# A change to a kernel

A Trainium2 kernel in raw Bass. Each change is traced through the code before it is run; then its result is given, and at the end why.

## The inputs

From the reference program:

~~~python
D_MODEL = 1024
BATCH = 1
SEQ = 256
DEPTH = 2
DEC_BATCH = 8
DEC_SEQ = 1
PAST_LEN = 2048
PAGE_SIZE = 128
N_RET_LAYERS = (DEPTH + 1) // 2
N_HG_LAYERS = DEPTH // 2
RET_HEADS = 4
RET_DK = D_MODEL // RET_HEADS
RET_DV = 2 * D_MODEL // RET_HEADS
RET_QK = RET_HEADS * RET_DK
RET_V = RET_HEADS * RET_DV
HG_EXPAND = 128
HG_HEADS = D_MODEL // HG_EXPAND
HG_DK = HG_EXPAND
HG_DV = D_MODEL // HG_HEADS
HG_W = HG_HEADS * HG_DK
D_FF = 2816
N_EXPERTS = 8
TOP_K = 2
D_FF_EXPERT = 3584
CHUNK = 64
ROPE_THETA = 10000.0
NORM_EPS = 1e-6
GN_EPS = 1e-5
kernel_name = "retnet_hgrn2_hybrid_moe_step"
F32 = jnp.float32
_drawn_inputs = setup_inputs
def setup_inputs(seed: int = 0) -> dict:
    key = jax.random.key(seed)
    ks = jax.random.split(key, 24)
    nrm = lambda k, shape, s: jax.random.normal(k, shape, F32) * s
    d = D_MODEL
    return {
        "x_prompt": nrm(ks[0], (BATCH, SEQ, d), 1.0),
        "x_sample": nrm(ks[1], (DEC_BATCH, DEC_SEQ, d), 1.0),
        "state_retention": nrm(ks[2], (N_RET_LAYERS, DEC_BATCH, RET_HEADS, RET_DK, RET_DV), 0.1),
        "state_hgrn": nrm(ks[3], (N_HG_LAYERS, DEC_BATCH, HG_HEADS, HG_DK, HG_DV), 0.5),
        "norm_mix_g": 1.0 + nrm(ks[4], (DEPTH, d), 0.02),
        "norm_ffn_g": 1.0 + nrm(ks[5], (DEPTH, d), 0.02),
        "final_norm_g": 1.0 + nrm(ks[6], (d,), 0.02),
        "ret_w_in": nrm(ks[7], (N_RET_LAYERS, d, 2 * RET_QK + 2 * RET_V), d ** -0.5),
        "ret_gn_g": 1.0 + nrm(ks[8], (N_RET_LAYERS, RET_V), 0.02),
        "ret_w_out": nrm(ks[9], (N_RET_LAYERS, RET_V, d), RET_V ** -0.5),
        "hg_w_in": nrm(ks[10], (N_HG_LAYERS, d, 4 * HG_W), d ** -0.5),
        "hg_lb_param": 1.0 + nrm(ks[11], (DEPTH, HG_W), 0.1),
        "hg_norm_g": 1.0 + nrm(ks[12], (N_HG_LAYERS, HG_HEADS * HG_DV), 0.02),
        "hg_w_out": nrm(ks[13], (N_HG_LAYERS, HG_HEADS * HG_DV, d), (HG_HEADS * HG_DV) ** -0.5),
        "ffn_w_gate": nrm(ks[14], (N_RET_LAYERS, d, D_FF), d ** -0.5),
        "ffn_w_up": nrm(ks[15], (N_RET_LAYERS, d, D_FF), d ** -0.5),
        "ffn_w_down": nrm(ks[16], (N_RET_LAYERS, D_FF, d), D_FF ** -0.5),
        "moe_router": nrm(ks[17], (N_HG_LAYERS, d, N_EXPERTS), d ** -0.5),
        "moe_w_gate": nrm(ks[18], (N_HG_LAYERS, N_EXPERTS, d, D_FF_EXPERT), d ** -0.5),
        "moe_w_up": nrm(ks[19], (N_HG_LAYERS, N_EXPERTS, d, D_FF_EXPERT), d ** -0.5),
        "moe_w_down": nrm(ks[20], (N_HG_LAYERS, N_EXPERTS, D_FF_EXPERT, d), D_FF_EXPERT ** -0.5),
    }
def setup_inputs(seed=0):
    import zlib
    import numpy as np
    out = dict(_drawn_inputs(seed))
    spreads = {}
    factors = {}
    for name, (base, spread) in spreads.items():
        noise = np.random.default_rng([zlib.crc32(name.encode()), seed]).standard_normal(out[name].shape)
        drawn = base * np.exp(spread * noise) if base else spread * noise
        out[name] = __import__('jax').numpy.asarray(drawn.astype(out[name].dtype))
    for name, factor in factors.items():
        out[name] = (out[name] * factor).astype(out[name].dtype)
    return out
~~~

## The kernel

This version passes the check below. Parts that the changes do not touch are left out, as marked.

~~~python
from contextlib import ExitStack
import numpy as np
import concourse.bass as bass
from concourse import mybir
ALU = mybir.AluOpType
ACT = mybir.ActivationFunctionType
F32 = mybir.dt.float32
F32R = mybir.dt.float32r
I32 = mybir.dt.int32
U32 = mybir.dt.uint32
AX = mybir.AxisListType
P = 128
D = 1024
KD = D // P
NP_ = 256
NS = 8
NT = NP_ + NS
PAST = 2048
RH, RDK, RDV = 4, 256, 512
# ... lines 20 to 22 left out
NE, FE = 8, 3584
C = 96
ROUNDS = -(-NT // C)
# ... lines 26 to 28 left out
PIECE = 4096
RING = 7
DRING = 3
N_SLOT = 3
HI_SLOT = 4
# ... lines 34 to 42 left out
HSLOTS = 3
AHEAD = 2
CONST = {}
# ... lines 46 to 49 left out
    CONST[_n] = (_at, _at + _w)
    _at += _w
NCONST = _at
FIRST = CONST["cos"][0]
def constants():
    c = np.zeros((P, NCONST), np.float32)
    def put(name, v):
        a, b = CONST[name]
        c[:v.shape[0], a:b] = v.reshape(v.shape[0], -1)
# ... lines 59 to 65 left out
    lg = np.log1p(-np.exp2(-5.0 - np.arange(RH)))
    s, t = np.arange(P)[:, None], np.arange(P)[None, :]
    scale = RDK ** -0.5
# ... lines 69 to 74 left out
    for st in range(2):
# ... lines 76 to 85 left out
    put("mean_gn", np.full((P, P), 1.0 / RDV, f))
    put("ones", np.ones((P, P), f))
    put("col_gn", np.broadcast_to(np.eye(8) / RDV, (P, 8, 8)).astype(f))
# ... lines 89 to 95 stand in the diff
    put("valid", va)
    put("reset", np.broadcast_to((np.arange(NP_) % CHUNK != 0), (P, NP_)).astype(f))
    lv = np.zeros((P, 7, P), f)
    for l in range(7):
        m = 1 << l
        lv[:, l] = (s // (2 * m) == t // (2 * m)) & (s % (2 * m) < m) & (t % (2 * m) >= m)
    put("lvl", lv)
    put("eps", np.broadcast_to(np.array([NEPS, GEPS]), (P, 2)).astype(f))
# ... lines 104 to 109 stand in the diff
PAIRS = NS * RH // 2
PAIR_TILE = [8 + 12 * p // 5 for p in range(PAIRS)]
# ... lines 112 to 122 left out
def fills():
    order = []
    add = order.append
# ... lines 126 to 131 left out
    def tile(kind, i):
        nonlocal n
        add(((kind, i), n % 4))
        n += 1
# ... lines 136 to 172 left out
        tile("wo", i)
# ... lines 174 to 178 left out
        tile("fd", i)
# ... lines 180 to 184 left out
    for t in range(16):
# ... lines 186 to 191 left out
        for p in products_after(t):
            for j in range(2 if p == 2 else 4):
                add(((("kt", j) if p == 1 else ("cr", j) if p == 2 else ("lv", max(p - 2, 0), j)), 4 + j))
        if t == 12:
# ... lines 196 to 214 stand in the diff
        assert name not in out
        out[name] = (b, count[b])
        count[b] += 1
    return out, count
def hybrid_step(nc, ins, outs):
    FILL, BANKS = fills()
    with ExitStack() as ctx:
        def sb(name, shape, dt=F32, scope=ctx):
            return scope.enter_context(nc.sbuf_tensor(name, shape, dt))
        def sem(name):
            return ctx.enter_context(nc.semaphore(name))
        cst = sb("cst", [P, NCONST])
        vec = sb("vec", [P, NVEC])
        lbt = sb("lbt", [P, 8, 8])
        small = sb("small", [P, 320])
        with ExitStack() as mixers:
            ring = sb("ring", [P, RING * PIECE], scope=mixers)
            x_mem = sb("xT", [P, KD * NT], scope=mixers)
            arena = sb("arena", [P, 14256], scope=mixers)
            h_mem = sb("hT", [P, KD * NT], scope=mixers)
            std = sb("std", [P, NT], scope=mixers)
            rstd = sb("rstd", [P, NT], scope=mixers)
# ... lines 237 to 256 left out
        earena = sb("expert_arena", [P, 9776])
        ps = ctx.enter_context(nc.psum_tensor("ps", [P, 8, 512], F32))
        def piece(s):
            return ring[:, s * PIECE:(s + 1) * PIECE]
        def cc(name):
            a, b = CONST[name]
            return cst[:, a:b]
        ident, ones = cc("ident"), cc("ones")
# ... lines 265 to 270 left out
        lvl = cc("lvl").bitcast(I32).rearrange("p (l m) -> p l m", l=7)
        eps_n, eps_g = cc("eps")[:, 0:1], cc("eps")[:, 1:2]
        def part(tensor, a, *shape):
            n = int(np.prod(shape))
            v = tensor[:, a:a + n]
            if len(shape) == 2:
                return v.rearrange("p (a b) -> p a b", a=shape[0])
            if len(shape) == 3:
                return v.rearrange("p (a b c) -> p a b c", a=shape[0], b=shape[1])
            return v
        xT = part(x_mem, 0, KD, NT)
        hT = part(h_mem, 0, KD, NT)
        scratch = (HI_SLOT + 1) * PIECE
# ... lines 284 to 320 left out
        hsq = part(arena, 2112, 8, NT)
        hk = part(arena, 4224, 8, NT)
        hgt = part(arena, 6336, 8, NT)
        bcum = part(arena, 8448, 8, NP_)
        i_tok = part(arena, 10496, 2, D)
# ... lines 326 to 332 stand in the diff
        osq = part(arena, 0, 8, NT)
# ... lines 334 to 344 stand in the diff
        y_out = cst[:, CONST["rowsel"][0]:CONST["rowsel"][1]]
        xe_hi = part(xe_parts, 0, 8, C)
        xe_lo = part(xe_parts, 8 * C, 8, C)
# ... lines 348 to 372 stand in the diff
        ya = part(ring, 0, 3, D)
        yb = part(ring, 3072, 3, D)
        yf = part(ring, 6144, 3, D)
# ... lines 376 to 391 left out
        squares = sem("squares")
        h_ready = sem("h_ready")
# ... lines 394 to 403 left out
        fw_lo_ok = sem("dense_weights_low")
        fw_used = sem("dense_weights_used")
# ... lines 406 to 412 stand in the diff
        unit_s = [sem(f"unit_state_in{j}") for j in range(UNITS)]
        unit_pe = sem("pair_multiplied")
# ... lines 415 to 424 left out
        hs_store = sem("hgrn_state_stored")
        hu_in = [sem(f"hunit_state_in{j}") for j in range(HUNITS)]
# ... lines 427 to 432 stand in the diff
        rows_ok = sem("output_rows_ready")
        sel_ok = sem("selection_ready")
        x_scattered = sem("x_rows_scattered")
        x_row_in = sem("expert_x_rows_in")
        xg_full = sem("gathered")
        xe_hi_ok = sem("expert_x_high")
        xe_ok = sem("expert_x_low")
# ... lines 440 to 446 left out
        w_used = sem("expert_weights_used")
# ... lines 448 to 451 left out
        all_stored = sem("all_y_stored")
# ... lines 453 to 457 left out
        def bank(name, parts=P):
            return ps[0:parts, FILL[name][0], :]
        def filled(eng, name):
            b, k = FILL[name]
            eng.wait_ge(bank_full[b], k + 1)
        def frees(ins, name):
            ins.then_inc(bank_free[FILL[name][0]], 1)
        def freed(eng, name):
            b, k = FILL[name]
            eng.wait_ge(bank_free[b], k + 1)
# ... lines 468 to 525 left out
        for a, kind in enumerate(("hf", "hq", "hi", "hg")):
# ... lines 527 to 590 left out
        def bank_t(z):
            return ps[:, 6 + z, 0:4 * C].rearrange("p (a s) -> p a s", a=4)
# ... lines 593 to 597 left out
        hg_pout = outs["hg_p"][0, 0].rearrange("h d e -> d h e")
# ... lines 599 to 602 left out
        def _(sp):
            sp.wait_ge(s_x, 32)
            for n, (name, loads) in enumerate(dense):
                if n >= DRING:
                    consumed(sp, LAST_BLOCK[dense[n - DRING][0]])
                for j, (src, k, w) in enumerate(loads):
                    dst = piece(n % DRING)[:, j * k * w:(j + 1) * k * w].rearrange("p (k n) -> p k n", k=k)
# ... lines 610 to 615 left out
            def reused(e, t):
# ... lines 617 to 619 left out
                sp.wait_ge(w_used, e * NHALF + (2 * prev + 2 + HSLOTS))
            def load_piece(e, t):
                kind, c, z = EXPERT[t]
                sp.dma_start(moe_dest(kind, c, t), moe_source(e, kind, c, z)).then_inc(moe_arrived[t % RING], 16)
            def load_rows(i):
                sp.dma_start(x_row[0:C, :], y_scr[bass.ds(i * C, C), :]).then_inc(x_row_in, 16)
            for t in range(EP):
                if t == X_AT:
# ... lines 628 to 634 stand in the diff
                    for j in range(2):
                        sp.wait_ge(hu_out[j], 16 * len(range(j, HH, HUNITS)))
                elif t < RING:
                    filled(sp, LAST_READ[MOE_SLOT[t]])
                    if MOE_SLOT[t] == N_SLOT:
                        sp.wait_ge(hu_out[2], 16 * len(range(2, HH, HUNITS)))
# ... lines 641 to 653 left out
            rounds = sp.value_load(nri[0:1, 0:1], min_val=1, max_val=ROUNDS)
# ... lines 655 to 659 left out
        def _(pool):
# ... lines 661 to 696 left out
            for h in range(HH):
                freed(pool, ("ib", 1, h))
# ... lines 699 to 706 stand in the diff
                for w in range(2):
                    pool.indirect_dma_start(y_scr[:, :], bass.IndirectOffsetOnAxis(ap=rowi[0:m, w, t:t + 1], axis=0),
                                            h_tok[0:m, t, :], None).then_inc(x_scattered, 16)
            pool.wait_ge(all_stored, 1)
# ... lines 711 to 717 left out
        def _(act):
            A = nc.scalar
            steps = [0]
            def link(i):
                steps[0] += 1
                i.then_inc(act_step, 1)
                act.wait_ge(act_step, steps[0])
            act.dma_start(x_in[:, 0:2, :], ins["x_prompt"][0].rearrange("(t p) d -> p t d", p=P)).then_inc(s_x, 16)
            act.dma_start(x_in[0:NS, 2, :], ins["x_sample"].rearrange("b s d -> (b s) d")).then_inc(s_x, 16)
            act.dma_start(cst[:, 0:FIRST], ins["consts"][:, 0:FIRST]).then_inc(s_c, 16)
            for src, r, n in ((ins["norm_mix_g"].rearrange("l (k p) -> (l k) p", p=P), VEC["mix"], 16),
                              (ins["norm_ffn_g"].rearrange("l (k p) -> (l k) p", p=P), VEC["ffn"], 16),
                              (ins["ret_gn_g"].rearrange("l (k p) -> (l k) p", p=P), VEC["gn"], 16),
                              (ins["hg_norm_g"].rearrange("l (k p) -> (l k) p", p=P), VEC["hgn"], 8),
# ... lines 732 to 747 stand in the diff
            def gain(n, c):
                for k in (2 * c, 2 * c + 1):
                    A.activation(h_full[:, k, :], xT[:, k, :], ACT.Copy,
                                 scale=vec[:, GAIN[n] + k:GAIN[n] + k + 1]).then_inc(x_gain_ok, 1)
            def split_norm(n, hi):
                gain(n, 3)
                for c in range(4):
                    act.wait_ge(h_full_ok, 4 * n + c + 1)
                    A.copy(hi[:, 2 * c:2 * c + 2, :], h_full[:, 2 * c:2 * c + 2, :]).then_inc(h_hi_ok, 1)
# ... lines 757 to 891 left out
            for t in range(16):
# ... lines 893 to 917 left out
                if t == 12:
# ... lines 919 to 922 left out
                    freed(act, ("itr", 8))
                    for j in range(2):
# ... lines 925 to 960 stand in the diff
            def high(i, g):
# ... lines 962 to 964 left out
                act.wait_ge(w_used, i * NHALF + (g + 1))
                A.copy(half_hi(g), half_raw(g)).then_inc(w_hi_ok, 1)
            def x_high(i, z):
                act.wait_ge(xg_full, i * 2 + (z + 1))
                A.copy(xe_hi[:, 4 * z:4 * z + 4, :], bank_t(1 - z)).then_inc(xe_hi_ok, 1)
            def hidden_high(i, c, z):
# ... lines 971 to 977 stand in the diff
                A.copy(y_out[0:C, :], ps[0:C, 4:6, :].rearrange("p a n -> p (a n)")).then_inc(y_free, 1)
                act.wait_ge(y_free, i + 1)
                act.dma_start(y_scr[bass.ds(i * C, C), :], y_out[0:C, :]).then_inc(y_store, 16)
            with act.Fori(0, rounds) as r:
                with act.Fori(0, NE) as e:
                    i = r * NE + e
                    for g in range(NHALF):
# ... lines 985 to 997 left out
                        if g == AFTER_T3:
                            hidden_high(i, 3, 0)
                            x_high(i + 1, 0)
                        if g == AFTER_XB:
# ... lines 1002 to 1008 stand in the diff
                A.activation(ysq[0:m, :], yf[0:m, t, :], ACT.Square, accum_out=fsum[0:m, t:t + 1]).then_inc(fin_sq, 1)
                act.wait_ge(fin_sq, t + 1)
                A.activation(fsum[0:m, t:t + 1], fsum[0:m, t:t + 1], ACT.Sqrt, bias=eps_n[0:m], scale=1.0 / D)\
                    .then_inc(fin_std, 1)
            for t in range(3):
# ... lines 1014 to 1016 left out
                else:
# ... lines 1018 to 1023 stand in the diff
                act.wait_ge(unit_out[s_], 16 * len(range(s_, NS * RH, UNITS)))
        @block.vector
        def _(dve):
            V = nc.vector
            steps = [0]
            def link(i):
                steps[0] += 1
                i.then_inc(dve_step, 1)
                dve.wait_ge(dve_step, steps[0])
# ... lines 1033 to 1045 left out
            def bounds():
                link(V.tensor_tensor(lbt[:, 0, :], a0, a1, ALU.max))
                link(V.tensor_tensor(lbt[:, 1, :], a0, lbt[:, 0, :], ALU.subtract))
                V.tensor_tensor(lbt[:, 2, :], a1, lbt[:, 0, :], ALU.subtract).then_inc(lb_in, 1)
# ... lines 1050 to 1052 left out
                link(V.tensor_tensor(lbt[:, 1, :], lbt[:, 1, :], lbt[:, 4, :], ALU.mult))
                link(V.tensor_tensor(lbt[:, 2, :], lbt[:, 2, :], lbt[:, 4, :], ALU.mult))
# ... lines 1055 to 1067 stand in the diff
                for c in range(5):
                    if c < 4:
# ... lines 1070 to 1095 left out
            def rotate(a):
                dst = qT if a < 4 else kT
# ... lines 1098 to 1222 left out
                    frees(V.tensor_tensor(xT[:, i, :], xT[:, i, :], bank(("fd", i))[:, 0:NT], ALU.add), ("fd", i))
# ... lines 1224 to 1247 left out
            def exponents(p):
# ... lines 1249 to 1251 left out
                L = lev[p % 2]
# ... lines 1253 to 1277 left out
            def operands(p):
                l = HG_LEVEL[p]
                dve.wait_ge(lev_exp, p)
                L = lev[p % 2]
# ... lines 1282 to 1288 left out
                else:
                    L = L.rearrange("p (h t) -> p h t", h=8)
# ... lines 1291 to 1365 left out
            V.reciprocal(rstd[0:8, :], std[0:8, :]).then_inc(r8_ok, 1)
            for h in range(HH + 1):
                if h < HH:
                    filled(dve, ("hrs", h))
                    frees(V.tensor_tensor(oH[:, h, :], oH[:, h, :], bank(("hrs", h))[:, 0:NT], ALU.mult), ("hrs", h))
                if h:
# ... lines 1372 to 1435 stand in the diff
                dve.wait_ge(xe_hi_ok, i * 2 + (z + 1))
                V.tensor_tensor(xe_lo[:, 4 * z:4 * z + 4, :], bank_t(1 - z), xe_hi[:, 4 * z:4 * z + 4, :].bitcast(F32),
                                ALU.subtract).then_inc(xe_ok, 1)
            def hidden_low(i, c, z):
# ... lines 1440 to 1447 stand in the diff
                    for g in range(NHALF):
                        dve.wait_ge(w_hi_ok, i * NHALF + (g + 1))
                        V.tensor_tensor(half_lo(g), half_raw(g), half_hi(g).bitcast(F32), ALU.subtract)\
                            .then_inc(w_lo_ok, 1)
                        if g in AFTER_U:
# ... lines 1453 to 1455 left out
                            dve.wait_ge(w_used, i * NHALF + (last_half("u", c) + 1 + HSLOTS))
# ... lines 1457 to 1462 left out
                        if g == AFTER_T3:
                            hidden_low(i, 3, 0)
# ... lines 1465 to 1470 stand in the diff
                    dve.wait_ge(ya_in[t], 32)
                    link(V.scalar_tensor_tensor(out=yf[0:m, t, :], in0=ya[0:m, t, :], scalar=wab[0:m, t, 0:1],
# ... lines 1473 to 1483 left out
        def _(pe):
            def claim(name):
                b, k = FILL[name]
                if k:
                    pe.wait_ge(bank_free[b], k)
            def close(ins, name):
                ins.then_inc(bank_full[FILL[name][0]], 1)
            def mm(out, lhsT, rhs, first=True, last=True):
                return nc.tensor.matmul(out, lhsT, rhs, start=first, stop=last)
# ... lines 1493 to 1503 left out
            close(i, ("xt", 4))
            pe.wait_ge(s_v, 80)
# ... lines 1506 to 1516 stand in the diff
                o = bank(name)[:, 0:NT]
                if k0 + base == 0:
# ... lines 1519 to 1706 left out
            def attention_product(p):
# ... lines 1708 to 1712 left out
                L = lev[p % 2].rearrange("p (h t) -> p h t", h=8)
                if p == 1:
                    L = lev[1].rearrange("p (n t) -> p n t", t=P)
# ... lines 1716 to 1727 left out
                else:
                    for j in range(4):
                        name = ("lv", max(p - 2, 0), j)
                        claim(name)
                        for a in range(4):
                            h, z = 2 * j + a // 2, a % 2
                            if p:
                                x, y = L[:, h, P * z:P * z + P], L[:, h, P * z:P * z + P]
                            else:
# ... lines 1737 to 1756 stand in the diff
                    freed(pe, ("lv", 7, j))
                freed(pe, ("cr", 0))
                freed(pe, ("cr", 1))
                for j in range(4):
                    claim(("ho", j))
                    for a in range(2):
                        h = 2 * j + a
                        o = bank(("ho", j))[:, 256 * a:256 * a + 256]
                        i0, i1 = i_tok[:, 0, P * h:P * h + P], i_tok[:, 1, P * h:P * h + P]
                        mm(o[:, 0:P], i0, att[:, h, 0, :])
                        mm(o[:, P:256], i0, cross[:, h, :], True, False)
                        i = mm(o[:, P:256], i1, att[:, h, 1, :], False, True)
                    close(i, ("ho", j))
# ... lines 1770 to 1775 left out
            for t in range(16):
# ... lines 1777 to 1782 left out
                    attention_product(p)
# ... lines 1784 to 1835 stand in the diff
                                            ident[0:C, 0:C])
                j.then_inc(xg_full, 1)
# ... lines 1838 to 1902 left out
def kernel(**inputs):
# ... lines 1904 to 1908 left out
    ins = {n: nc.dram_tensor("in_" + n, a.shape, mybir.dt.from_np(a.dtype), kind="ExternalInput").ap()
           for n, a in arrays.items()}
    outs = {n: nc.dram_tensor("out_" + n, s, F32, kind="ExternalOutput").ap() for n, s in OUTPUTS}
# ... lines 1912 to 1914 left out
~~~

## The check

Each version is built for the chip and then run in the instruction-level simulator with its race detector on. The run must end, and the outputs must be finite and agree with the reference within bounds. A version can fail by a data race, a semaphore race, a deadlock, NaN or inf, wrong values, a read of memory that it has not written, or a refusal by the build. The simulator fills memory that was never written with NaN and refuses most reads of bytes that still belong to an earlier tile.

## Change 1, to the kernel above

~~~diff
--- before.py
+++ after.py
@@ -89,7 +89,7 @@
     put("col_hg", np.broadcast_to(np.eye(8) / P, (P, 8, 8)).astype(f))
     put("rowsel", np.broadcast_to(np.eye(8)[:, :, None], (8, 8, P)).astype(f))
     put("ltri", (s < t).astype(f))
-    put("slot", np.broadcast_to(np.arange(C), (P, C)).astype(f))
+    put("slot", np.broadcast_to(np.arange(1, C + 1), (P, C)).astype(f))
     put("exp8", np.broadcast_to(np.arange(8), (P, 8)).astype(f))
     va = np.ones((P, 3), f)
     va[NS:, 2] = 0
@@ -104,6 +104,7 @@
     return c
 GAMMA = [float(np.float32(1.0 - 2.0 ** (-5 - h))) for h in range(RH)]
 GAIN = (0, 16, 8)
+GAIN3 = 24
 VEC = {"mix": 0, "ffn": 16, "gn": 32, "hgn": 48, "lb": 56}
 NVEC = 72
 QK_TILES = [[2 * h, 2 * h + 1, 8 + 2 * h, 9 + 2 * h] for h in range(RH)]
@@ -196,19 +197,23 @@
             for j in range(4):
                 add((("ho", j), 4 + j))
         if t == 13:
-            for j in range(2):
-                add((("hs", j), 2 + j))
             add((("hvar", 0), 4))
     for h in range(HH):
         add((("hrs", h), 4 + (h + 1) % 4))
     assert n % 4 == 0
     for i in range(8):
-        tile("hw", i)
-    add((("ms", 3), 7))
-    for j in range(12):
-        add((("tok", j), j % 6))
-    add((("lg", 0), 6))
-    add((("rk", 0), 7))
+        add((("hw", i), i % 3))
+        if i == 0:
+            add((("lg", 0), 7))
+            add((("ms", 3), 3))
+        if i in (0, 4):
+            for t in range(3):
+                add((("tok", t, i // 4), 4 + t))
+    add((("lgt", 0), 7))
+    add((("mst", 0), 3))
+    add((("hs", 0), 2))
+    add((("hs", 1), 0))
+    add((("rk", 0), 1))
     count = [0] * 8
     out = {}
     for name, b in order:
@@ -326,7 +331,6 @@
         cross = part(arena, 12544, 8, P)
         itmp = part(arena, 13568, 2, NT)
         lev = [part(ring, scratch + 2048 * j, 2048) for j in range(2)]
-        hs_out = part(ring, scratch, 8, P)
         hunit = [part(ring, a, NS, P) for a in (scratch + 4096, scratch + 5120, spare)]
         kd_tok = part(ring, scratch + 6144, 16, P)
         zeros = part(ring, scratch + 7168, 1, D)
@@ -334,11 +338,17 @@
         oH = hk
         fsmp = part(small, 64, 8, 8)
         tots = part(small, 128, 4, 8)
+        w_rt = part(small, 160, 8, 8)
+        w_pad = part(arena, 6336, 8, 32)
+        lg_row = arena[0:8, 6592:6592 + NT]
+        std_row = arena[0:1, 13568:13568 + NT]
         x_tok = part(earena, 0, 3, D)
         h_tok = part(earena, 3072, 3, D)
         gsel = part(earena, 6144, 3, C)
         act_g = part(earena, 6432, D)
         hide = part(earena, 7456, D)
+        hs_out = part(earena, 7456, 8, P)
+        g_row = cst[:, CONST["lvl"][0] - 128:CONST["lvl"][1]]
         frees_at = 9264
         gfin = cst[:, CONST["dmask"][0]:CONST["dmask"][1]]
         x_row = cst[:, CONST["lvl"][0] - 128:CONST["lvl"][1]]
@@ -348,25 +358,25 @@
         hide_hi = part(hide_parts, 0, 8, C)
         hide_lo = part(hide_parts, 8 * C, 8, C)
         RB = frees_at
-        w_rt = part(earena, RB, 8, 8)
+        reff = part(earena, RB, 3)
+        rstd_tok = part(earena, RB + 4, 3)
+        top2 = part(earena, RB + 8, 3, 2)
+        wsum = part(earena, RB + 16, 3)
+        wab = part(earena, RB + 20, 3, 2)
+        rounds_f = part(earena, RB + 28, 3)
+        nri = earena[:, RB + 32:RB + 33].bitcast(I32)
         lg = part(earena, RB + 64, 3, 8)
-        prb = part(earena, RB + 88, 3, 8)
         m8 = part(earena, RB + 112, 3, 8)
         ix = earena[:, RB + 136:RB + 160].bitcast(U32).rearrange("p (a b) -> p a b", a=3)
         ixf = part(earena, RB + 160, 3, 8)
-        oa = part(earena, RB + 184, 3, 8)
-        ob = part(earena, RB + 208, 3, 8)
+        oab = part(earena, RB + 184, 2, 3, 8)
         mm_ = part(earena, RB + 232, 3, 8)
         rk = part(earena, RB + 256, 4, 8)
-        r1 = part(earena, RB + 288, 3, 8)
-        reff = part(earena, RB + 312, 3)
-        wab = part(earena, RB + 440, 3, 4)
-        va = part(earena, RB + 452, 2, 3)
-        vt = part(earena, RB + 458, 2, 3)
-        rowf = part(earena, RB + 464, 2, 3)
-        rowi = earena[:, RB + 470:RB + 476].bitcast(U32).rearrange("p (a b) -> p a b", a=2)
-        nrf = part(earena, RB + 476, 4)
-        nri = earena[:, RB + 480:RB + 481].bitcast(I32)
+        r1 = part(earena, RB + 288, 2, 3, 8)
+        va = part(earena, RB + 336, 2, 3)
+        vt = part(earena, RB + 344, 2, 3)
+        rowf = part(earena, RB + 352, 2, 3)
+        rowi = earena[:, RB + 360:RB + 366].bitcast(U32).rearrange("p (a b) -> p a b", a=2)
         red3 = part(earena, RB + 484, 3)
         fsum = part(earena, RB + 488, 3)
         frs = part(earena, RB + 492, 3)
@@ -406,7 +416,8 @@
         x_gain_ok = sem("x_times_gain")
         o_hi_ok = sem("o_high")
         sq_summed = sem("squares_summed")
-        pad_ok = sem("pad_rows_cleared")
+        rt_ok = sem("router_times_gain")
+        h_tok_ok = sem("normed_rows_ready")
         e_in = sem("softmax_shifted")
         fin_in = sem("combined")
         s_store = sem("ret_state_stored")
@@ -427,6 +438,7 @@
         hu_decayed = sem("hunit_decayed")
         hu_out = [sem(f"hunit_stored{j}") for j in range(HUNITS)]
         rt_in = sem("router_loaded")
+        rows_in = sem("gain_rows_loaded")
         e_ok = sem("softmax_exp")
         mask_ok = sem("choice_ready")
         route_ok = sem("rounds_ready")
@@ -628,7 +640,6 @@
                     sp.wait_ge(x_scattered, 96)
                     load_rows(2)
                 if t < RING and MOE_SLOT[t] == HI_SLOT + 1:
-                    sp.wait_ge(hs_store, 16)
                     filled(sp, ("lv", 7, 3))
                 elif t < RING and MOE_SLOT[t] == HI_SLOT + 2:
                     filled(sp, ("hs", 1))
@@ -699,8 +710,11 @@
                 pool.dma_start(hg_out[h], hunit[h % HUNITS]).then_inc(hu_out[h % HUNITS], 16)
                 if h and h - 1 + HUNITS < HH:
                     load_h(h - 1 + HUNITS)
-            for j in range(6, 12):
-                freed(pool, ("tok", j))
+            pool.dma_start(w_rt, ins["moe_router"][0].rearrange("(k p) e -> p k e", p=P)).then_inc(rt_in, 16)
+            pool.dma_start(gfin, ins["final_norm_g"].partition_broadcast(P)).then_inc(rows_in, 16)
+            freed(pool, ("lv", 4, 3))
+            pool.dma_start(g_row, ins["norm_ffn_g"][1].partition_broadcast(P)).then_inc(rows_in, 16)
+            pool.wait_ge(h_tok_ok, 3)
             pool.wait_ge(rows_ok, 1)
             for t in range(3):
                 m = P if t < 2 else NS
@@ -732,16 +746,15 @@
                               (ins["hg_lb_param"].rearrange("l (k p) -> (l k) p", p=P), VEC["lb"], 16)):
                 act.dma_start(vrow[r:r + n, :], src).then_inc(s_v, 16)
             def norm(n):
-                kind = ("wo", "fd", "hw")[n - 1]
-                sq = hsq if n == 3 else hT
+                kind = ("wo", "fd")[n - 1]
                 if not n:
                     for j in range(6):
                         freed(act, ("xt", j))
                 for c in range(4):
                     if n:
                         freed(act, (kind, 2 * c + 1))
-                    A.activation(sq[:, 2 * c:2 * c + 2, :], xT[:, 2 * c:2 * c + 2, :], ACT.Square).then_inc(squares, 1)
-                    if n < 3 and c < 3:
+                    A.activation(hT[:, 2 * c:2 * c + 2, :], xT[:, 2 * c:2 * c + 2, :], ACT.Square).then_inc(squares, 1)
+                    if c < 3:
                         gain(n, c)
                 filled(act, ("ms", n))
                 frees(A.activation(std[:, :], bank(("ms", n))[:, 0:NT], ACT.Sqrt, bias=eps_n), ("ms", n))
@@ -925,36 +938,32 @@
                         freed(act, ("ho", 2 * j))
                         freed(act, ("ho", 2 * j + 1))
                         A.activation(osq[:, 4 * j:4 * j + 4, :], oH[:, 4 * j:4 * j + 4, :], ACT.Square).then_inc(sq_ok, 1)
-                if t == 13:
-                    for j in range(2):
-                        filled(act, ("hs", j))
-                        frees(A.copy(hs_out[:, 4 * j:4 * j + 4, :], bank(("hs", j)).rearrange("p (a t) -> p a t", a=4)),
-                              ("hs", j))
-                    freed(act, ("hs", 0))
-                    freed(act, ("hs", 1))
-                    act.dma_start(hg_pout, hs_out).then_inc(hs_store, 16)
             filled(act, ("hvar", 0))
             frees(A.activation(std[0:8, :], bank(("hvar", 0), 8)[:, 0:NT], ACT.Sqrt, bias=eps_n[0:8]), ("hvar", 0))
             for h in range(HH):
                 freed(act, ("hrs", h))
                 A.copy(oH_hi[:, h, :], oH[:, h, :]).then_inc(o_hi_ok, 1)
+            def x_rows(q):
+                for t in range(3):
+                    m = P if t < 2 else NS
+                    filled(act, ("tok", t, q))
+                    frees(A.copy(x_tok[0:m, t, 512 * q:512 * q + 512], bank(("tok", t, q), m)), ("tok", t, q))
             for i in range(8):
                 ahead(("hw", i))
-            act.wait_ge(hs_store, 16)
-            norm(3)
-            act.wait_ge(h_ready, 20)
-            act.dma_start(w_rt, ins["moe_router"][0].rearrange("(k p) e -> p k e", p=P)).then_inc(rt_in, 16)
-            act.dma_start(gfin, ins["final_norm_g"].partition_broadcast(P)).then_inc(rt_in, 16)
-            for j in range(12):
-                filled(act, ("tok", j))
-                src = bank(("tok", j))
-                dst, t, q = (x_tok, j // 2, j % 2) if j < 6 else (h_tok, (j - 6) // 2, j % 2)
-                m = P if t < 2 else NS
-                if j >= 6 and t == 2:
-                    act.wait_ge(pad_ok, 1)
-                frees(A.copy(dst[0:m, t, 512 * q:512 * q + 512], src[0:m, :]), ("tok", j))
-            act.wait_ge(e_in, 1)
-            A.activation(prb, prb, ACT.Exp).then_inc(e_ok, 1)
+                freed(act, ("hw", i))
+                A.activation(hsq[:, i, :], xT[:, i, :], ACT.Square).then_inc(squares, 1)
+                if i == 5:
+                    x_rows(0)
+            filled(act, ("ms", 3))
+            frees(A.activation(std_row, bank(("ms", 3), 1)[:, 0:NT], ACT.Sqrt, bias=eps_n[0:1]), ("ms", 3))
+            x_rows(1)
+            for j in range(2):
+                filled(act, ("hs", j))
+                frees(A.copy(hs_out[:, 4 * j:4 * j + 4, :], bank(("hs", j)).rearrange("p (a t) -> p a t", a=4)),
+                      ("hs", j))
+            freed(act, ("hs", 0))
+            freed(act, ("hs", 1))
+            act.dma_start(hg_pout, hs_out).then_inc(hs_store, 16)
             act.wait_ge(route_ok, 1)
             rounds = act.value_load(nri[0:1, 0:1], min_val=1, max_val=ROUNDS)
             act.sem_inc(y_store, 16)
@@ -971,7 +980,11 @@
                 act.wait_ge(t_full, i * T_BANKS + turned(c, z))
                 A.copy(hide_hi[:, 4 * z:4 * z + 4, :], bank_t(z)).then_inc(hide_hi_ok, 1)
             for z in range(2):
-                x_high(0, z)
+                act.wait_ge(xg_full, z + 1)
+                for k in range(4):
+                    i = A.activation(xe_hi[:, 4 * z + k, :], bank_t(1 - z)[:, k, :], ACT.Copy,
+                                     scale=vec[:, GAIN3 + 4 * z + k:GAIN3 + 4 * z + k + 1])
+                i.then_inc(xe_hi_ok, 1)
             def store_y(i):
                 act.wait_ge(w_used, i * NHALF + HSLOTS)
                 act.wait_ge(y_store, i * 16 + 16)
@@ -1002,7 +1015,12 @@
                             x_high(i + 1, 1)
             store_y(rounds * NE)
             act.wait_ge(y_store, rounds * (16 * NE) + 32)
-            A.copy(frs[:, 0:1], red3[:, 0:1]).then_inc(all_stored, 1)
+            A.copy(frs[:, 0:1], rounds_f[:, 0:1]).then_inc(all_stored, 1)
+            act.wait_ge(e_in, 1)
+            for t in range(3):
+                m = P if t < 2 else NS
+                i = A.activation(top2[0:m, t, :], top2[0:m, t, :], ACT.Exp, scale=rstd_tok[0:m, t:t + 1])
+            i.then_inc(e_ok, 1)
             for t in range(3):
                 m = P if t < 2 else NS
                 act.wait_ge(fin_in, t + 1)
@@ -1018,6 +1036,7 @@
                     act.dma_start(outs["y_s"].rearrange("b s d -> (b s) d"), yf[0:NS, 2, :]).then_inc(out_done, 16)
             act.wait_ge(out_done, 48)
             act.wait_ge(s_store, 16 * RH)
+            act.wait_ge(hs_store, 16)
             for s_ in range(HUNITS):
                 act.wait_ge(hu_out[s_], 16 * len(range(s_, HH, HUNITS)))
             for s_ in range(UNITS):
@@ -1055,13 +1074,6 @@
                 link(V.tensor_tensor(lbt[:, 5, :], lbt[:, 1, :], lbt[:, 2, :], ALU.add))
                 link(V.tensor_tensor(lbt[:, 6, :], lbt[:, 5, :], lbt[:, 1, :], ALU.subtract))
                 link(V.tensor_scalar(lbt[:, 7, :], lbt[:, 6, :], -1.0, 1.0, ALU.mult, ALU.add))
-            def norm(n, gain):
-                freed(dve, ("ms", n))
-                link(V.reciprocal(rstd[:, :], std[:, :]))
-                filled(dve, ("ms", n))
-                for k in range(KD):
-                    V.scalar_tensor_tensor(out=hT[:, k, :], in0=xT[:, k, :], scalar=vec[:, gain + k:gain + k + 1],
-                                           in1=rstd[:, :], op0=ALU.mult, op1=ALU.mult).then_inc(h_ready, 1)
             def split_norm(n, hi, lo):
                 freed(dve, ("ms", n))
                 link(V.reciprocal(rstd[:, :], std[:, :]))
@@ -1372,64 +1384,74 @@
                     dve.wait_ge(o_hi_ok, RH + h)
                     V.tensor_tensor(oH_lo[:, h - 1, :], oH[:, h - 1, :], oH_hi[:, h - 1, :].bitcast(F32), ALU.subtract)\
                         .then_inc(o_ok, 1)
+            dve.wait_ge(rt_in, 16)
+            link(V.memset(w_pad, 0.0))
+            V.tensor_tensor(w_pad[:, :, 0:8], w_rt,
+                            vec[:, GAIN3:GAIN3 + 8].unsqueeze(2).to_broadcast([P, 8, 8]), ALU.mult).then_inc(rt_ok, 1)
+            V.memset(lg, 0.0)
+            V.memset(mm_, 0.0)
             residual("hw")
-            norm(3, VEC["ffn"] + 8)
-            V.memset(h_tok[:, 2, :], 0.0).then_inc(pad_ok, 1)
-            link(V.memset(lg, 0.0))
             filled(dve, ("lg", 0))
+            frees(V.tensor_copy(lg_row, bank(("lg", 0), 8)[:, 0:NT]), ("lg", 0))
+            filled(dve, ("lgt", 0))
+            V.tensor_copy(lg[:, 0:2, :], bank(("lgt", 0))[:, 0:16].rearrange("p (t e) -> p t e", t=2))
+            frees(V.tensor_copy(lg[0:NS, 2, :], bank(("lgt", 0), NS)[:, 16:24]), ("lgt", 0))
+            freed(dve, ("lgt", 0))
             for t in range(3):
-                m = P if t < 2 else NS
-                i = V.tensor_copy(lg[0:m, t, :], bank(("lg", 0))[0:m, 8 * t:8 * t + 8])
-            frees(i, ("lg", 0))
-            freed(dve, ("lg", 0))
-            link(V.reduce_max(red3, lg, AX.X))
-            V.tensor_tensor(prb, lg, red3.unsqueeze(2).to_broadcast([P, 3, 8]), ALU.subtract).then_inc(e_in, 1)
-            dve.wait_ge(e_ok, 1)
-            link(V.reduce_sum(red3, prb, AX.X))
-            link(V.reciprocal(fsum, red3))
-            link(V.tensor_tensor(prb, prb, fsum.unsqueeze(2).to_broadcast([P, 3, 8]), ALU.mult))
+                i = V.max(m8[:, t, :], lg[:, t, :])
+            link(i)
             for t in range(3):
-                link(V.max(m8[:, t, :], prb[:, t, :]))
-                i = V.max_index(ix[:, t, :], m8[:, t, :], prb[:, t, :])
+                i = V.max_index(ix[:, t, :], m8[:, t, :], lg[:, t, :])
             link(i)
             link(V.tensor_copy(ixf, ix))
-            valid = cc("valid")
-            for t in range(3):
-                V.tensor_scalar(oa[:, t, :], cc("exp8"), ixf[:, t, 0:1], valid[:, t:t + 1], ALU.is_equal, ALU.mult)
-                i = V.tensor_scalar(ob[:, t, :], cc("exp8"), ixf[:, t, 1:2], valid[:, t:t + 1], ALU.is_equal, ALU.mult)
+            experts = cc("exp8").unsqueeze(1).to_broadcast([P, 3, 8])
+            for w in range(2):
+                i = V.tensor_tensor(oab[:, w], experts, ixf[:, :, w:w + 1].to_broadcast([P, 3, 8]), ALU.is_equal)
             link(i)
-            V.tensor_tensor(mm_, oa, ob, ALU.add).then_inc(mask_ok, 1)
-            link(V.tensor_tensor(wab[:, :, 2], m8[:, :, 0], m8[:, :, 1], ALU.add))
-            link(V.reciprocal(wab[:, :, 3], wab[:, :, 2]))
-            V.tensor_tensor(wab[:, :, 0], m8[:, :, 0], wab[:, :, 3], ALU.mult)
-            V.tensor_tensor(wab[:, :, 1], m8[:, :, 1], wab[:, :, 3], ALU.mult)
+            V.tensor_tensor(mm_[:, 0:2, :], oab[:, 0, 0:2, :], oab[:, 1, 0:2, :], ALU.add)
+            V.tensor_tensor(mm_[0:NS, 2, :], oab[0:NS, 0, 2, :], oab[0:NS, 1, 2, :], ALU.add).then_inc(mask_ok, 1)
+            filled(dve, ("mst", 0))
+            V.reciprocal(rstd_tok[:, 0:2], bank(("mst", 0))[:, 0:2])
+            frees(V.reciprocal(rstd_tok[0:NS, 2:3], bank(("mst", 0), NS)[:, 2:3]), ("mst", 0))
+            V.tensor_scalar(rowf, ixf[:, :, 0:2].rearrange("p t w -> p w t"), float(C), float(C), ALU.mult, ALU.add)
             filled(dve, ("rk", 0))
             frees(V.tensor_copy(rk, bank(("rk", 0))[:, 0:32].rearrange("p (a e) -> p a e", a=4)), ("rk", 0))
             freed(dve, ("rk", 0))
+            freed(dve, ("mst", 0))
             dve.wait_ge(mask_ok, 1)
-            link(V.tensor_scalar(reff, rk[:, 0:3, 0], 1.0, None, ALU.add))
-            link(V.tensor_tensor(reff, reff, mm_[:, :, 0], ALU.mult))
-            link(V.tensor_scalar(reff, reff, -1.0, None, ALU.add))
+            V.scalar_tensor_tensor(out=reff, in0=rk[:, 0:3, 0], scalar=1.0, in1=mm_[:, :, 0], op0=ALU.add, op1=ALU.mult)
+            V.tensor_tensor(r1, rk[:, 0:3, :].unsqueeze(1).to_broadcast([P, 2, 3, 8]), oab, ALU.mult)
+            link(V.reduce_max(rounds_f[:, 0:1], rk[:, 3, :], AX.X))
             for t in range(3):
-                j = V.tensor_scalar(gsel[:, t, :], cc("slot"), reff[:, t:t + 1], None, ALU.is_equal)
-            j.then_inc(sel_ok, 1)
-            link(V.reduce_max(nrf[:, 0:1], rk[:, 3, :], AX.X))
-            link(V.memset(nrf[:, 1:2], 1.0))
-            for r in range(1, ROUNDS):
-                link(V.tensor_scalar(nrf[:, 2:3], nrf[:, 0:1], float(r * C), None, ALU.is_gt))
-                link(V.tensor_tensor(nrf[:, 1:2], nrf[:, 1:2], nrf[:, 2:3], ALU.add))
-            V.tensor_copy(nri, nrf[:, 1:2]).then_inc(route_ok, 1)
+                m = P if t < 2 else NS
+                i = V.tensor_scalar(gsel[0:m, t, :], cc("slot")[0:m], reff[0:m, t:t + 1], rstd_tok[0:m, t:t + 1],
+                                    ALU.is_equal, ALU.mult)
+            i.then_inc(sel_ok, 1)
+            V.tensor_scalar(rounds_f[:, 1:2], rounds_f[:, 0:1], float(C), 1.0, ALU.is_gt, ALU.add)
+            V.tensor_scalar(rounds_f[:, 2:3], rounds_f[:, 0:1], float(2 * C), None, ALU.is_gt)
+            link(V.reduce_sum(va, r1, AX.X))
+            V.tensor_tensor(nri, rounds_f[:, 1:2], rounds_f[:, 2:3], ALU.add).then_inc(route_ok, 1)
             dve.sem_inc(hide_ok, 1)
-            for w, o in enumerate((oa, ob)):
-                link(V.tensor_tensor(r1, rk[:, 0:3, :], o, ALU.mult))
-                link(V.reduce_sum(va[:, w, :], r1, AX.X))
-                link(V.tensor_scalar(rowf[:, w, :], ixf[:, :, w], float(C), float(C), ALU.mult, ALU.add))
-                link(V.tensor_tensor(rowf[:, w, :], rowf[:, w, :], va[:, w, :], ALU.add))
-                for r in range(1, ROUNDS):
-                    link(V.tensor_scalar(vt[:, w, :], va[:, w, :], float(r * C), float((NE - 1) * C), ALU.is_ge,
-                                         ALU.mult))
-                    link(V.tensor_tensor(rowf[:, w, :], rowf[:, w, :], vt[:, w, :], ALU.add))
-            V.tensor_copy(rowi, rowf).then_inc(rows_ok, 1)
+            V.tensor_scalar(vt, va, float(C), None, ALU.is_ge)
+            link(V.tensor_tensor(rowf, rowf, va, ALU.add))
+            link(V.scalar_tensor_tensor(out=vt, in0=va, scalar=float(2 * C), in1=vt, op0=ALU.is_ge, op1=ALU.add))
+            V.scalar_tensor_tensor(out=rowi, in0=vt, scalar=float((NE - 1) * C), in1=rowf, op0=ALU.mult, op1=ALU.add)\
+                .then_inc(rows_ok, 1)
+            dve.wait_ge(rows_in, 32)
+            filled(dve, ("hs", 1))
+            for t in range(3):
+                m = P if t < 2 else NS
+                freed(dve, ("tok", t, 1))
+                V.scalar_tensor_tensor(out=h_tok[0:m, t, :], in0=x_tok[0:m, t, :], scalar=rstd_tok[0:m, t:t + 1],
+                                       in1=g_row[0:m, :], op0=ALU.mult, op1=ALU.mult).then_inc(h_tok_ok, 1)
+            dve.wait_ge(hs_store, 16)
+            for z in range(2):
+                dve.wait_ge(xe_hi_ok, z + 1)
+                for k in range(4):
+                    i = V.scalar_tensor_tensor(out=xe_lo[:, 4 * z + k, :], in0=bank_t(1 - z)[:, k, :],
+                                               scalar=vec[:, GAIN3 + 4 * z + k:GAIN3 + 4 * z + k + 1],
+                                               in1=xe_hi[:, 4 * z + k, :].bitcast(F32), op0=ALU.mult, op1=ALU.subtract)
+                i.then_inc(xe_ok, 1)
             dve.wait_ge(route_ok, 1)
             rounds = dve.value_load(nri[0:1, 0:1], min_val=1, max_val=ROUNDS)
             def x_low(i, z):
@@ -1440,8 +1462,6 @@
                 dve.wait_ge(hide_hi_ok, i * T_BANKS + turned(c, z))
                 V.tensor_tensor(hide_lo[:, 4 * z:4 * z + 4, :], bank_t(z),
                                 hide_hi[:, 4 * z:4 * z + 4, :].bitcast(F32), ALU.subtract).then_inc(hide_lo_ok, 1)
-            for z in range(2):
-                x_low(0, z)
             with dve.Fori(0, rounds) as r:
                 with dve.Fori(0, NE) as e:
                     i = r * NE + e
@@ -1465,6 +1485,11 @@
                             x_low(i + 1, 0)
                         if g == AFTER_XB:
                             x_low(i + 1, 1)
+            V.tensor_tensor(top2, m8[:, :, 0:2], m8[:, :, 0:1].to_broadcast([P, 3, 2]), ALU.subtract).then_inc(e_in, 1)
+            dve.wait_ge(e_ok, 1)
+            link(V.reduce_sum(wsum, top2, AX.X))
+            link(V.reciprocal(wsum, wsum))
+            link(V.tensor_tensor(wab, top2, wsum.unsqueeze(2).to_broadcast([P, 3, 2]), ALU.mult))
             for t in range(4):
                 if t < 3:
                     m = P if t < 2 else NS
@@ -1506,11 +1531,10 @@
             close(nc.tensor.transpose(bank(("xt", 5))[:, 0:NVEC], vrow[0:NVEC, :], ident[0:NVEC, 0:NVEC]), ("xt", 5))
             def mean_square(n):
                 claim(("ms", n))
-                sq = hsq if n == 3 else hT
                 for k in range(KD):
                     if k % 2 == 0:
                         pe.wait_ge(squares, 4 * n + k // 2 + 1)
-                    i = mm(bank(("ms", n))[:, 0:NT], cc("mean_d"), sq[:, k, :], k == 0, k == KD - 1)
+                    i = mm(bank(("ms", n))[:, 0:NT], cc("mean_d"), hT[:, k, :], k == 0, k == KD - 1)
                 close(i, ("ms", n))
             def product(n, x_hi, x_lo, ready=None):
                 name, _, _, _, _, _, k0, k1, base = blocks[n]
@@ -1737,20 +1761,9 @@
                                 x, y = hk[:, h, P * z:P * z + P], hq[:, h, P * z:P * z + P]
                             i = mm(bank(name)[:, P * a:P * a + P], x, y)
                         close(i, name)
-            def state_product():
-                freed(pe, ("itr", 6))
-                freed(pe, ("itr", 7))
+            def head_outputs():
                 for j in range(4):
                     freed(pe, ("kt", j))
-                for j in range(2):
-                    claim(("hs", j))
-                    for a in range(4):
-                        h = 4 * j + a
-                        for st in range(2):
-                            i = mm(bank(("hs", j))[:, P * a:P * a + P], kd_tok[:, 2 * h + st, :],
-                                   i_tok[:, st, P * h:P * h + P], st == 0, st == 1)
-                    close(i, ("hs", j))
-            def head_outputs():
                 freed(pe, ("itr", 6))
                 freed(pe, ("itr", 7))
                 for j in range(4):
@@ -1784,52 +1797,88 @@
                 if t == 12:
                     head_outputs()
                 if t == 13:
-                    state_product()
                     head_squares()
             pe.wait_ge(r8_ok, 2)
             for h in range(HH):
                 claim(("hrs", h))
                 close(mm(bank(("hrs", h))[:, 0:NT], rowsel[0:8, h, :], rstd[0:8, :]), ("hrs", h))
+            def finished(k):
+                freed(pe, ("hw", k))
+                if not k:
+                    pe.wait_ge(rt_ok, 1)
+                    claim(("lg", 0))
+                i = mm(bank(("lg", 0), 32)[:, 0:NT], w_pad[:, k, :], xT[:, k, :], k == 0, k == 7)
+                if k == 7:
+                    close(i, ("lg", 0))
+                for t in range(3):
+                    m = P if t < 2 else NS
+                    name = ("tok", t, k // 4)
+                    if k % 4 == 0:
+                        claim(name)
+                    i = nc.tensor.transpose(bank(name)[0:m, P * (k % 4):P * (k % 4) + P], xT[:, k, P * t:P * t + m], ident)
+                    if k % 4 == 3:
+                        close(i, name)
+                if not k:
+                    claim(("ms", 3))
+                pe.wait_ge(squares, 12 + k + 1)
+                i = mm(bank(("ms", 3), 1)[:, 0:NT], cc("mean_d")[:, 0:1], hsq[:, k, :], k == 0, k == 7)
+                if k == 7:
+                    close(i, ("ms", 3))
+            def state_product(j):
+                freed(pe, ("itr", 6))
+                freed(pe, ("itr", 7))
+                claim(("hs", j))
+                for a in range(4):
+                    h = 4 * j + a
+                    for st in range(2):
+                        i = mm(bank(("hs", j))[:, P * a:P * a + P], kd_tok[:, 2 * h + st, :],
+                               i_tok[:, st, P * h:P * h + P], st == 0, st == 1)
+                close(i, ("hs", j))
             for i in range(8):
                 for n in blocks_of(("hw", i)):
                     product(n, oH_hi, oH_lo, (lambda k: pe.wait_ge(o_ok, RH + k + 1)) if i == 0 else None)
-            mean_square(3)
-            pe.wait_ge(h_ready, 20)
-            for j in range(12):
-                src, t, q = (xT, j // 2, j % 2) if j < 6 else (hT, (j - 6) // 2, j % 2)
-                m = P if t < 2 else NS
-                claim(("tok", j))
-                for a in range(4):
-                    i = nc.tensor.transpose(bank(("tok", j))[0:m, P * a:P * a + P], src[:, 4 * q + a, P * t:P * t + m],
-                                            ident)
-                close(i, ("tok", j))
-            pe.wait_ge(rt_in, 32)
-            claim(("lg", 0))
+                if i:
+                    finished(i - 1)
+            finished(7)
+            freed(pe, ("lg", 0))
+            claim(("lgt", 0))
             for t in range(3):
                 m = P if t < 2 else NS
-                for k in range(KD):
-                    i = mm(bank(("lg", 0))[0:m, 8 * t:8 * t + 8], hT[:, k, P * t:P * t + m], w_rt[:, k, :], k == 0, k == 7)
-            close(i, ("lg", 0))
+                i = nc.tensor.transpose(bank(("lgt", 0), m)[:, 8 * t:8 * t + 8], lg_row[:, P * t:P * t + m], ident[0:8, 0:8])
+            close(i, ("lgt", 0))
+            freed(pe, ("ms", 3))
+            claim(("mst", 0))
+            for t in range(3):
+                m = P if t < 2 else NS
+                i = nc.tensor.transpose(bank(("mst", 0), m)[:, t:t + 1], std_row[:, P * t:P * t + m], ident[0:1, 0:1])
+            close(i, ("mst", 0))
+            state_product(0)
             pe.wait_ge(mask_ok, 1)
             claim(("rk", 0))
             for t in range(4):
                 for s in range(min(t + 1, 3)):
-                    i = mm(bank(("rk", 0))[:, 8 * t:8 * t + 8], cc("ltri") if s == t else ones, mm_[:, s, :],
+                    m = P if s < 2 else NS
+                    i = mm(bank(("rk", 0))[:, 8 * t:8 * t + 8], (cc("ltri") if s == t else ones)[0:m, :], mm_[0:m, s, :],
                            s == 0, s == min(t, 2))
             close(i, ("rk", 0))
-            for j in range(6, 12):
-                freed(pe, ("tok", j))
-            freed(pe, ("rk", 0))
-            pe.wait_ge(route_ok, 1)
-            rounds = pe.value_load(nri[0:1, 0:1], min_val=1, max_val=ROUNDS)
-            pe.sem_inc(w_used, HSLOTS)
+            state_product(1)
+            for j in range(2):
+                freed(pe, ("hs", j))
+            for t in range(3):
+                freed(pe, ("tok", t, 1))
+            for name in ("lgt", "mst", "rk"):
+                freed(pe, (name, 0))
             pe.wait_ge(sel_ok, 1)
             for z in range(2):
                 for k in range(4 * z, 4 * z + 4):
                     for t in range(3):
-                        j = mm(ps[:, 7 - z, C * (k % 4):C * (k % 4) + C], h_tok[:, t, P * k:P * k + P], gsel[:, t, :],
+                        m = P if t < 2 else NS
+                        j = mm(ps[:, 7 - z, C * (k % 4):C * (k % 4) + C], x_tok[0:m, t, P * k:P * k + P], gsel[0:m, t, :],
                                t == 0, t == 2)
                 j.then_inc(xg_full, 1)
+            pe.wait_ge(route_ok, 1)
+            rounds = pe.value_load(nri[0:1, 0:1], min_val=1, max_val=ROUNDS)
+            pe.sem_inc(w_used, HSLOTS)
             def turn_rows(z):
                 for k in range(4 * z, 4 * z + 4):
                     j = nc.tensor.transpose(ps[:, 7 - z, C * (k % 4):C * (k % 4) + C], x_row[0:C, P * k:P * k + P],
~~~

### Trace

1. The hunks in order.
- `slot` runs 1..C; `GAIN3 = 24` is new.
- `fills` puts `hw` on banks 0-2, `ms 3` and `mst` on 3, `tok` on 4-6, `lg` and `lgt` on 7, `hs` on 2 and 0, `rk` on 1.
- `hs_out` moves to `earena`. `w_rt` moves to `small`. `w_pad`, `lg_row`, `std_row` sit in `arena`, `g_row` in `cst`, and router scratch is renumbered.
- Semaphores `rt_ok`, `h_tok_ok`, `rows_in` are added and `pad_ok` is dropped.
- SP drops its `hs_store` wait; Pool issues three loads.
- ACT squares per tile, copies token rows, stores the state later, takes the softmax after the loops.
- DVE pads the router, routes on raw logits, builds `h_tok`.
- PE interleaves `finished(k)`, delays `state_product`, gathers from `x_tok`.

2. Gains and slots. `norm_ffn_g` starts at 16 with eight columns per layer, so layer 1 is 24..31, matching `GAIN3`. `reff` is (rank+1)*mask. An unrouted row gives 0 and matches no slot in 1..96; rank 0 matches slot 1 at column 0; rank 95 matches slot 96. The old subtraction of 1 is correctly gone.

3. Bank order, traced on PE.
- `hrs` uses 5,6,7,4,5,6,7,4, so `lg` on 7 waits for `hrs 6`, and `tok` on 4-6 waits for `hrs 7`, 4 and 5.
- Product 3 claims bank 0 after `hw 0` is freed.
- `tok(t,0)` closes in `finished(3)`, after product 4. `tok(t,1)` claims in `finished(4)`, after product 5.
- Can that deadlock? ACT at i=5 waits `freed(act, ("hw", 5))`; product 5 precedes `finished(4)` on PE, so `hw 5` can be freed without `tok(t,1)`. ACT then runs `x_rows(0)`, freeing `tok(t,0)`, and later `ahead` calls follow. No cycle shows.
- The last fills are `hs 0` after `hw 5`, `hs 1` after `hw 6`, `rk` after `hw 7`. Each bank's claim order matches the list.

4. `squares`. Three norms of four leave 12. `finished(k)` waits `12 + k + 1`: 13 for k=0, 17 for k=4, 20 for k=7. Each increment follows `freed(act, ("hw", i))`, so `xT[:, i]` is final.
The old `norm(3)` wrote `hsq` after `hw 1`, while later products still ran. That buffer was therefore already written beside the `oH_hi`/`oH_lo` reads, and the new timing adds no new pair for `hsq`.

5. Shapes on PE.
- `lg` takes [128,32] by [128,264] into 32 partitions, and DVE reads 8.
- `ms 3` takes a [128,1] stationary of 1/D into one partition.
- `lgt` turns [8,m] with an 8x8 identity into [m,8]. `mst` turns [1,m] with a 1x1 identity into [m,1].
- The PSUM page of the Trainium skill makes a second open group with `first_mm` in one bank × quadrant harmful. Here `lg`, `ms 3` and each `tok` have separate banks; the `rk` and `hs` column groups run one after another.

6. Unwritten bytes.
- `rstd_tok[0:NS, 2:3]` is the only write of its third column, so rows 8 and up of it are unset. Its readers use `[0:m, t:t+1]` throughout: `gsel`, `h_tok`, the ACT Exp.
- `gsel[0:m]` and `x_tok[0:m]` are read with the same m.
- `lg` and `mm_` are memset whole, so `m8`, `top2`, `wsum` are finite on padding rows (difference 0).
- The rank matmul uses 8 rows for s=2 in both operands.

7. Routing arithmetic. The row is C + e*C + rank + r*(NE-1)*C, with r from `va >= C` plus `va >= 2C`. `ROUNDS` is 3, so two comparisons suffice. Rounds are 1 + (n>96) + (n>192).
Weights: top-two differences scaled by rstd, exponentiated and normalised, equal the renormalised softmax. Selecting on unnormalised logits keeps the order, since rstd is positive.

8. DVE read-after-write. The Vector page says the drain does not protect a same-engine read. `reff` and `r1` precede a linked `reduce_max`; `rounds_f[:,1:3]` precede the linked `reduce_sum`; `vt` precedes the linked `rowf` add; `rowf`'s first write precedes `freed(dve, ("rk", 0))`; `rstd_tok` is followed by `freed(dve, ("mst", 0))`. `w_pad` has a linked memset. No unprotected pair appears.

9. Router scratch: `oab` 184..232, `mm_` 232..256, `rk` 256..288, `r1` 288..336, `va` 336..342, `vt` 344..350, `rowf` 352..358, `rowi` 360..366. The early group ends at 33, before `lg` at 64. Nothing overlaps.
`w_pad` ends at 6592, where `lg_row` starts.

10. Constants overwritten by Pool. `g_row` covers `lvl`, yet its wait is `freed(pool, ("lv", 4, 3))`, though `lv 7` exists. Could levels 5..7 still read masks? Pool first passes `freed(pool, ("ib", 1, h))` for all eight heads. PE stops at t=12 for `freed(pe, ("lv", 7, j))`. If `ib 1 7` is filled after t=12, the masks are dead. The fill lines are left out, so this stays open.
The later `x_row` load follows `x_scattered`, which follows `h_tok_ok`, so `g_row` has been read by then.

11. `state_product` moved. Its old `kt` waits now stand in `head_outputs`, earlier on PE, so `kd_tok` is covered. Slot 6 loads wait `filled(sp, ("hs", 1))`, after the last `kd_tok` read. Slot 5 no longer holds `hs_out`, so the dropped wait goes with it.
`hs_out` shares `hide`; DVE waits `hs_store` before producing `xe_lo`, and ACT's end waits it as well.

12. Banks 6 and 7 for the gather. PE waits `tok(t,1)`, `lgt`, `mst`, `rk` freed and `sel_ok`. `bank_t(1-z)` is bank 7-z. ACT reads it after `xg_full`, DVE after `xe_hi_ok`, so the two readers of one bank do not meet.

13. `x_tok` is now written at i=5, while products 6 and 7 still read `oH_hi` and `oH_lo`. Does `earena` share bytes with these? The allocation lines and those buffers' addresses are left out. If `earena` began with `arena`, `x_tok` at t=2 would cover `hsq` columns of k=0 and 1, whose matmuls precede the closing of `tok` in `finished(3)`. That timing fits. The `oH` halves cannot be checked.

14. Weighing. No printed line yields a fault. The riskiest new access is the early `x_rows(0)` write, closed towards `hsq` by `filled(act, ("tok", t, q))`; next is `g_row`, left open in step 10. If the forecast is wrong, a data race on hidden aliasing would be met first. The forecast is a pass.

Verdict before the run: it passes the check (chance of passing: 71 in 100).

### Result

The version produced NaN or inf.

~~~text
NonfiniteError: expert_arena has 240 nonfinite elements, 31.25%
~~~

## Trying a fix

The message counts 240 nonfinite elements in `expert_arena`, 31.25% of 768, which is 128 rows x 3 x 2: the size of `wab`. The 240 are 2 elements on each of the 120 padding rows, 8 to 127, of t=2. There `lg` is 0, so `m8` is 0 and `top2` is 0. The new Exp runs on `top2[0:m, t, :]` with m=`NS`, so those rows stay 0 instead of becoming 1. `reduce_sum` then gives `wsum` 0, `reciprocal` gives inf, and 0 times inf in the `wab` product is NaN. Step 6 of the trace missed this. The change set it off with the whole-tile `wsum` and `wab` lines. A repair must form weights only on rows that were exponentiated. Widening the Exp would read the unwritten rows of `rstd_tok`, so the DVE lines are narrowed.

~~~diff
--- before.py
+++ after.py
@@ -1488,7 +1488,9 @@
             V.tensor_tensor(top2, m8[:, :, 0:2], m8[:, :, 0:1].to_broadcast([P, 3, 2]), ALU.subtract).then_inc(e_in, 1)
             dve.wait_ge(e_ok, 1)
-            link(V.reduce_sum(wsum, top2, AX.X))
-            link(V.reciprocal(wsum, wsum))
-            link(V.tensor_tensor(wab, top2, wsum.unsqueeze(2).to_broadcast([P, 3, 2]), ALU.mult))
+            for t in range(3):
+                m = P if t < 2 else NS
+                link(V.reduce_sum(wsum[0:m, t:t + 1], top2[0:m, t, :], AX.X))
+                link(V.reciprocal(wsum[0:m, t:t + 1], wsum[0:m, t:t + 1]))
+                link(V.tensor_scalar(wab[0:m, t, :], top2[0:m, t, :], wsum[0:m, t:t + 1], None, ALU.mult))
             for t in range(4):
                 if t < 3:
~~~

Every row now summed holds exp(0)=1 plus a positive term, so each reciprocal is finite and the valid weights are unchanged. The printed reader takes `wab[0:m, t, 0:1]`; a left-out reader of the second weight likely keeps the same rows. If it reads all rows, it would meet unwritten bytes. Six more linked steps raise `dve_step` consistently. The routing and expert loops come earlier in the program, so the remaining risk is mostly in the final combine or the value comparison. Chance of passing: 88 in 100.

The patched version passed the check.

The run confirms that the weight arithmetic on padding rows raised the message and that nothing left out reads those rows of `wab` unwritten; the patched version was not run on a chip. The count alone does not single out `wab`: the broadcast `wsum` operand of the same product also has 128 x 3 x 2 elements, of which the 240 on padding rows are inf. Both readings point to the same product and the same zero sum. The patch cures the fault, giving up three whole-tile operations for nine linked ones. "A repair must form weights only on rows that were exponentiated" is too strong: raising `wsum` to at least 0.5 on all rows before the reciprocal would also do, since the sums of valid rows are about 1 or more and the padding rows would get finite weights of 0.

## Why change 1 failed

The deciding rule comes from the check and its message: nonfinite values on the way can fail, even in rows that no output uses. Before the change `A.activation(prb, prb, ACT.Exp)` covered every row, so padding rows had positive sums and both reciprocals were finite.

On a chip the fault should be harmless (not run): the combine reads `wab[0:m, t, 0:1]`, so padding rows reach no output. Only the checker objects.

The trace in hindsight. Step 6 went wrong: "`m8`, `top2`, `wsum` are finite on padding rows (difference 0)". That holds for `wsum` only as the sum, which is 0; the next line, `link(V.reciprocal(wsum, wsum))`, writes inf into the same place and was not evaluated. The same step had noted that the ACT Exp stops at m, so both facts stood together. Putting numbers through the lines after the loops would have shown 1/0.

Step 7 checked the weights only as a formula for real tokens.

Step 14's "No printed line yields a fault" is false for the same reason, since the Exp, the sum and the reciprocal are all printed. It guessed that a race on hidden aliasing would come first; the runs show none. Step 13's doubt was no finding, and the patched version leaves those buffers as they were.

To carry over. When a change cuts an Exp to the valid rows but leaves the following sum, reciprocal and product at full height, carry a padding row's numbers through to the last of them. A finite zero before a reciprocal whose result a full-height product reads fails a check for nonfinite values, even if no output uses that row.
